# A change to a kernel

A Trainium2 kernel in raw Bass. Each change is traced through the code before it is run; then its result is given, and at the end why.

## The inputs

From the reference program:

~~~python
D_MODEL = 1024
BATCH = 1
SEQ = 512
DEPTH = 1
D_MIX = D_MODEL
D_A = D_MIX // 2
D_B = D_MIX - D_A
CHUNK = 128
H_A = 4
HD_A = D_A // H_A
H_B = 4
HD_B = D_B // H_B
CONV_W = 31
D_FF = 4 * D_MODEL
IN_COLS = 2 * D_A + 2 * D_B
EPS = 1e-6
HEAD_DIM = 64
DSA_HEADS = 8
DIFF_HEADS = 4
DIFF_DIM = 64
IDX_HEADS = 8
IDX_DIM = 64
TOPK_MAX = 256
D_FF_2 = 4 * D_MODEL
ROPE_THETA = 10000.0
Q_BLOCK = 128
NEG = -1e30
DSA_W = DSA_HEADS * HEAD_DIM
DIFF_W = DIFF_HEADS * 2 * DIFF_DIM
MIX_W = DSA_W + DIFF_W
IN_SIZES = (DSA_W, DSA_W, DSA_W,
            IDX_HEADS * IDX_DIM, IDX_DIM, IDX_HEADS,
            DIFF_W, DIFF_W, DIFF_W)
IN_COLS_2 = int(sum(IN_SIZES))
SPLIT_POINTS = tuple(int(v) for v in np.cumsum(IN_SIZES)[:-1])
f32 = jnp.float32
_drawn_inputs = setup_inputs
def setup_inputs(seed=0):
    out = dict(first_inputs(seed))
    for name, value in second_inputs(seed + 1).items():
        if name != "x":
            out[name + "_2"] = value
    return out
def setup_inputs(seed=0):
    import zlib
    import numpy as np
    out = dict(_drawn_inputs(seed))
    spreads = {}
    factors = {'sgu_ln_g': 9.54,
     'sgu_ln_b': 23.607,
     'conv_ln_b': 3.391,
     'g_post_mix_2': 3.989,
     'g_pre_mlp_2': 12.617,
     'g_post_mlp_2': 45.136,
     'g_diff_sub_2': 12.129,
     'lambda_q1_2': 43.528,
     'lambda_k1_2': 200.0,
     'lambda_q2_2': 2.781,
     'sgu_b': 3.059}
    for name, (base, spread) in spreads.items():
        noise = np.random.default_rng([zlib.crc32(name.encode()), seed]).standard_normal(out[name].shape)
        drawn = base * np.exp(spread * noise) if base else spread * noise
        out[name] = __import__('jax').numpy.asarray(drawn.astype(out[name].dtype))
    for name, factor in factors.items():
        out[name] = (out[name] * factor).astype(out[name].dtype)
    return out
~~~

## The kernel

This version passes the check below. Parts that the changes do not touch are left out, as marked.

~~~python
from contextlib import ExitStack
import math
import numpy as np
import concourse.bass as bass
from concourse import mybir
F32 = mybir.dt.float32
F32R = mybir.dt.float32r
ALU = mybir.AluOpType
ACT = mybir.ActivationFunctionType
P = 128
D = 1024
S = 512
KT = D // P
TB = S // P
# ... lines 15 to 29 left out
LAM_INIT = 0.8 - 0.6 * math.exp(0.0)
# ... lines 31 to 34 left out
Q = S // 2
EARLY = slice(0, Q)
LATE = slice(Q, S)
# ... lines 38 to 67 left out
PIECES = {19: 1, 20: 1, 21: 1, 27: 2, 30: 2, 31: 2, 32: 2}
# ... lines 69 to 79 left out
def pieces_at(n):
    if n < min(PIECES):
        return range(0)
    first = sum(PIECES.get(m, 3) for m in range(min(PIECES), n))
# ... lines 84 to 108 left out
PAIR_RUNS = ((C_FF1 + PLAIN, PLAIN, FH // 2 - PLAIN // 2), (C_FF1 + 2 * FH, FH, FH // 2),
# ... lines 110 to 113 left out
def pairs_of(run):
    first = sum(count for _, _, count in PAIR_RUNS[:run])
    return range(first, first + PAIR_RUNS[run][2])
def run_of(p):
    return next(run for run in range(len(PAIR_RUNS)) if p in pairs_of(run))
# ... lines 119 to 124 left out
def slot_of(p, role):
    first, _, count = PAIR_RUNS[run_of(p)]
    return (first + 2 * count + role) % SLOTS
def free_at(p, role):
    first = PAIR_RUNS[run_of(p)][0]
# ... lines 130 to 134 left out
def build(nc, a):
    ctx = ExitStack()
    with ctx:
# ... lines 138 to 171 left out
        sq = [sb(f"sq{i}", [P, S]) for i in range(2)]
        sd = sb("sd", [P, 8])
        totals = sb("totals", [P, TB])
# ... lines 175 to 197 left out
        nlam = sb("nlam", [P, 8])
# ... lines 199 to 231 left out
        t_sides = [at("t_sides0", [P, 2, 2, 4, Q], F32R, behind), at("t_sides1", [P, 2, 2, 4, Q], F32R, tmp_at)]
# ... lines 233 to 243 left out
        relus = [sq[0], sq[1], tmb[2], tmp[3]]
        kept = [tmb[0], tmb[1], rb, vd[:, 2]]
        assert behind + 16384 <= nc.sbuf_usable_end, (behind + 16384, nc.sbuf_usable_end)
        bank = [ctx.enter_context(nc.psum_tensor(f"bank{i}", [P, S], F32)) for i in range(8)]
        NB = bank[7]
        sq_bank = [bank[6], bank[3]]
        conv_acc = [bank[5], bank[6]]
        tap_products = [tmb[0], tmb[1], ss, sq[0]]
# ... lines 252 to 254 left out
        DVE_TAPS = [(j, t) for j, t in taps_in_turn if j not in STARTED or t >= first_tap[j] + 2]
        turn_of = {jt: i for i, jt in enumerate(DVE_TAPS)}
# ... lines 257 to 263 stand in the diff
            sem("cols_loaded"), sem("rows_loaded"), sem("sguw_loaded"), sem("tables_loaded"))
        raw_loaded = [sem(f"raw_loaded{i}") for i in range(SLOTS)]
        high_ready, split_ready, chunk_done = sem("high_ready"), sem("split_ready"), sem("chunk_done")
# ... lines 267 to 269 left out
        sums_done, totals_ready, sd_ready, rn_ready, bc_done, bc_used = (
            sem("sums_done"), sem("totals_ready"), sem("sd_ready"), sem("rn_ready"), sem("bc_done"), sem("bc_used"))
        xh_ready, xl_ready, sq_ready, sq_added = sem("xh_ready"), sem("xl_ready"), sem("sq_ready"), sem("sq_added")
        x1_ready, part_done, conv_pool = sem("x1_ready"), sem("part_done"), sem("conv_pool")
        x1_kept, tap_ready, first_even_done = sem("x1_kept"), sem("tap_ready"), sem("first_even_done")
        evacuated, down_out = sem("evacuated"), sem("down_out")
# ... lines 276 to 287 left out
        square_ready, uh_ready, ul_ready = sem("square_ready"), sem("uh_ready"), sem("ul_ready")
        scaled_part, t_made, t_rounded, t_ready = (
            sem("scaled_part"), sem("t_made"), sem("t_rounded"), sem("t_ready"))
# ... lines 291 to 305 left out
        lam_exp, eps_scaled = sem("lam_exp"), sem("eps_scaled")
# ... lines 307 to 317 left out
        def pair_buffer(p, i):
            j = 2 * (place_in(p) % 2) + i
            return (sq[0], sq[1], ss, pair_buffer3[run_of(p)])[j][:]
        def first_product(p):
            return first_products[run_of(p)][:]
        def second_sum(p):
# ... lines 324 to 329 stand in the diff
            return ap.rearrange("p (half n) -> p n half", half=2)
        def by_token(ap):
            return ap.rearrange("p (n half) -> p half n", half=2)
        def two(ap):
            return ap.rearrange("p (half n) -> p half n", half=2)
        def quarters(ap, i):
            return two(ap)[:, :, P * i:P * i + P]
        block = ctx.enter_context(nc.Block())
        @block.sync
        def _(sp):
# ... lines 340 to 374 left out
            def load_behind_pairs(run):
                first, last = chunk_of(pairs_of(run)[0]), chunk_of(pairs_of(run)[-1]) + 2
                for n in range(first + SLOTS, last + SLOTS):
                    sp.wait_ge(sum_made, 4 * (pairs_of(run)[0] + (n - SLOTS - first) // 2 + 1))
# ... lines 379 to 407 left out
        def _(pool):
# ... lines 409 to 429 left out
            for i in range(4):
# ... lines 431 to 438 left out
                nc.gpsimd.tensor_tensor(wl[0][:, quarter], raw[0][:, quarter], wh[0][:, quarter].bitcast(F32),
                                        ALU.subtract).then_inc(half_split if i < 3 else split_ready, 1)
# ... lines 441 to 469 left out
            def head_low2(h):
                pool.wait_ge(xh_ready, 3 * KT + h + 1)
                nc.gpsimd.tensor_tensor(xl[:, 4 + h], kept[h][:], xh[:, 4 + h].bitcast(F32), ALU.subtract
                                        ).then_inc(xl_ready, 1)
# ... lines 474 to 502 left out
            def x4_squares():
                done = 5 * KT
                pool.wait_ge(sq_ready, done + 2)
                nc.gpsimd.tensor_tensor(ss[:], sq[0][:], sq[1][:], ALU.add).then_inc(sq_added, 2)
                for k in range(2, KT):
                    pool.wait_ge(sq_ready, done + k + 1)
                    pool.wait_ge(sq_added, done + k)
                    nc.gpsimd.tensor_tensor(ss[:], ss[:], sq[k % 2][:], ALU.add).then_inc(sq_added, 1)
# ... lines 511 to 544 left out
            def split_pairs(run):
                for p in pairs_of(run):
                    split_pair(p)
                n0, f0 = chunk_of(p) + 2, tile_pair(p) + 2
                for c in range(SLOTS):
# ... lines 550 to 553 left out
                    else:
                        pool.wait_ge(chunk_done, n0)
                        pool.wait_ge(ul_ready, f0)
# ... lines 557 to 588 left out
        def _(pe):
# ... lines 590 to 643 left out
            def several(n0, banks, tiles0, between=None, evacuated_before=None, lag=0, begun=0):
                for turn in range(8 + lag * (len(banks) - 1)):
# ... lines 646 to 660 left out
                    for c, b in enumerate(banks):
# ... lines 662 to 667 left out
                        pe.wait_ge(xl_ready, tiles0 + k + 1)
                        last = mm(bank[b][:], wh[s][:, k * P:k * P + P], xl[:, k], start=False, stop=k == 7)
                        if k == 7:
                            last.then_inc(chunk_done, 1)
# ... lines 672 to 677 stand in the diff
                for t in range(TB):
                    if i in TURNED_NORMS:
                        last = nc.tensor.transpose(NB[:, t * P:t * P + P], src[:, t * P:t * P + P], ident[:])
                    else:
                        last = mm(NB[:, t:t + 1], src[:, t * P:t * P + P], inv[:, which:which + 1],
                                  start=True, stop=True)
                if src2 is not None:
                    for t in range(TB):
                        last = mm(NB[:, 4 + t:5 + t], src2[:, t * P:t * P + P], inv[:, which:which + 1],
                                  start=True, stop=True)
                last.then_inc(sums_done, 1)
            def head_sums(h):
                at = 4 * (h % 2)
                if h == 0:
                    pe.wait_ge(bc_used, 8)
                elif h == 2:
                    pe.wait_ge(bc_used, 10)
# ... lines 695 to 701 left out
            def norm_sums_last(i, count):
                pe.wait_ge(bc_used, i)
                mean = inv[:, 0:1].to_broadcast([P, P])
                pe.wait_ge(sq_added, count - 1)
# ... lines 706 to 717 left out
            def norm_spread(i):
                pe.wait_ge(rn_ready, i + 1)
                r = rn1[:] if i == 6 else rn[:, 4:8] if i in (9, 11) else rn[:, 0:4]
                spread(NB, r).then_inc(bc_done, 1)
# ... lines 722 to 735 left out
            def mix_weight_sums():
                pe.wait_ge(sguw_masked, 1)
                pe.wait_ge(bc_used, 1)
                mm(NB[:], ones[:], sguw[:].rearrange("p a b -> p (a b)"), start=True, stop=True).then_inc(mix_sums, 1)
# ... lines 740 to 745 left out
            def first_chunk():
                for k in range(KT):
# ... lines 748 to 755 left out
                    pe.wait_ge(xl_ready, k + 1)
# ... lines 757 to 834 left out
            def out1_last(o):
# ... lines 836 to 841 left out
                if o >= 4:
                    pe.wait_ge(xl_ready, KT + o - 3)
# ... lines 844 to 849 left out
            for o in range(8):
                out1_highs(o, range(3, 4) if o < 2 else range(4))
                out1_lows(o)
                if o == 0:
                    norm_sums(2, sq[1], 1, head_sq, 2)
# ... lines 855 to 858 left out
                if o == 5:
                    norm_sums(3, sq[0], 1, head_sq, 3)
# ... lines 861 to 865 left out
            norm_sums(4, sq[1], 1, head_sq, 4)
# ... lines 867 to 869 left out
            for o in range(4, 8):
                out1_heads(o, range(3))
# ... lines 872 to 878 stand in the diff
                if c0 == C_FF2:
                    high_halves(c0, range(together), xl0, e0 - 4)
                several(c0, range(together), xl0, between, evacuated_before=e0 - 4, begun=c0 == C_FF2)
                pe.wait_ge(xl_ready, xl0 + KT)
                for c in range(together, PLAIN):
                    pe.wait_ge(split_ready, c0 + c + 1)
                    pe.wait_ge(evacuated, e0 + c - 3)
                    hooks = {0: lambda: feed_norm(i, squares)} if c == PLAIN - 1 else {}
                    chunk_transposed((c0 + c) % SLOTS, bank[c % 4][:], xh, xl, hooks=hooks)
            def product(out, slot, part, mh, ml):
                for k in range(4):
                    ks = slice(512 * part + k * P, 512 * part + k * P + P)
                    last = three(out, wh[slot][:, ks], wl[slot][:, ks], mh(k), ml(k), k == 0, k == 3)
                return last
            def pair(p):
                n, run = chunk_of(p), run_of(p)
# ... lines 895 to 899 left out
                if alone:
                    pe.wait_ge(evacuated, e - 2)
                    if run == 3:
                        pe.wait_ge(down_out, 16 + TB + 1)
                else:
                    pe.wait_ge(part_added, 5 * p - 3)
                product(out[0], slot[0], 0, lambda k: xh[:, k, EARLY], lambda k: xl[:, k, EARLY]
                        ).then_inc(product_done, 1)
                if alone:
                    if run in (0, 2):
                        pe.wait_ge(t_ready, 14 if run else 6)
                    if run == 3:
                        pe.wait_ge(down_out, 16 + TB + 2)
                else:
                    pe.wait_ge(part_added, 5 * p - 2)
                product(out[1], slot[0], 1, lambda k: xh[:, 4 + k, EARLY], lambda k: xl[:, 4 + k, EARLY]
                        ).then_inc(product_done, 1)
                if run == 3 and alone:
                    pe.wait_ge(down_out, 16 + TB + 3)
                if alone and run in (0, 2):
                    pe.wait_ge(t_ready, 16 if run else 8)
# ... lines 921 to 985 left out
            def logits(i0):
                for i in range(i0, i0 + 4):
# ... lines 988 to 991 left out
                    if i == 0:
# ... lines 993 to 996 left out
                        pe.wait_ge(bc_used, 8)
# ... lines 998 to 1006 left out
            pe.wait_ge(bc_used, 7)
# ... lines 1008 to 1056 left out
            def values(n):
# ... lines 1058 to 1065 left out
                else:
# ... lines 1067 to 1069 left out
                    elif tb == 0:
                        pe.wait_ge(xl_ready, 3 * KT + 4 + h - 1)
# ... lines 1072 to 1082 left out
            def out2_part(o, k, slot, out):
                pe.wait_ge(xl_ready, 3 * KT + (k + 4) % 8 + 1)
                ws = slice(k % 4 * 256 + o % 2 * P, k % 4 * 256 + o % 2 * P + P)
                return three(out[:], wh[slot][:, ws], wl[slot][:, ws], xh[:, k], xl[:, k], k % 4 == 0, k % 4 == 3)
            def out2_piece(piece):
                o, k = divmod(piece, 4)
                n = C_OUT2 + o // 2
                if k == 0:
# ... lines 1091 to 1094 left out
                    if o == 1:
                        pe.wait_ge(xl_ready, 3 * KT + DIFF_HEADS)
# ... lines 1097 to 1111 left out
            def step(n):
                if n + 2 < TILES:
                    scores(n + 2)
                if n in SPREAD_AT and SPREAD_AT[n] < 2:
                    h = SPREAD_AT[n]
                    pe.wait_ge(bc_used, 8 + h)
# ... lines 1118 to 1162 left out
            def rows_group(n0, h, d):
# ... lines 1164 to 1166 left out
                for j in range(tail):
# ... lines 1168 to 1172 left out
                    for t in order:
                        ts = slice(t * P, t * P + P)
                        out = bank[t if d else 4 + t][:]
                        if j == d == 0:
                            if t == 0:
                                pe.wait_ge(part_added, 5 * last_pair + 3 + 2 * h)
                            elif t == 1:
                                pe.wait_ge(ul_ready, tile_pair(last_pair))
                            else:
                                pe.wait_ge(sum_ready, 4 * last_pair + 4)
                        for kk in range(2):
                            f = 2 * j + kk
                            ws = slice(kk * 512, kk * 512 + 512)
                            if d == 0 and t == 0:
                                pe.wait_ge(ul_ready, 2 * FH + h * FH + f + 1)
# ... lines 1188 to 1216 left out
        def _(act):
# ... lines 1218 to 1222 left out
            def norm_sd(i):
                if i in TURNED_NORMS:
                    act.wait_ge(totals_ready, TURNED_NORMS.index(i) + 1)
                    A(sd[:, 0:TB], totals[:], ACT.Sqrt, scale=1.0 / D, bias=eps[:, 0:1]).then_inc(sd_ready, 1)
                    return
                act.wait_ge(sums_done, i + 1)
                A(sd[:, 0:TB], NB[:, 0:TB], ACT.Sqrt, bias=eps[:, 0:1]).then_inc(sd_ready, 1)
# ... lines 1230 to 1233 left out
            def norm_rb(i, out):
                act.wait_ge(bc_done, i + 1)
                A(out[:], NB[:], ACT.Copy).then_inc(bc_used, 1)
            squares = [0]
            def square(src, scale=1.0):
                i = squares[0]
                if i >= 2:
                    act.wait_ge(sq_added, i - 1)
                A(sq[i % 2][:], src, ACT.Square, scale=scale).then_inc(sq_ready, 1)
# ... lines 1243 to 1253 left out
            for k in range(KT):
                if k >= 2:
                    act.wait_ge(sq_added, k - 1)
# ... lines 1257 to 1266 left out
            def head_in(h):
                act.wait_ge(centered, h + 1)
                if h >= 2:
                    act.wait_ge(bc_used, h)
                    act.wait_ge(sums_done, h)
                A(sq[h % 2][:], bank[4][:], ACT.Square).then_inc(head_sq, 1)
                A(cm[:, h % 2], bank[4][:], ACT.Copy).then_inc(cm_ready, 1)
            def head_out(h):
                act.wait_ge(bc_used, h + 2)
# ... lines 1276 to 1358 left out
            for k in range(KT):
                act.wait_ge(x1_ready, k + 1)
                A(two(xh[:, k]), by_token(x1_bank[k % 4][:]), ACT.Copy, scale=col("norm2", k)).then_inc(xh_ready, 1)
                A(two(x[:, k]), by_token(x1_bank[k % 4][:]), ACT.Copy).then_inc(x1_kept, 1)
                act.wait_ge(x1_kept, k + 1)
                square(x[:, k])
# ... lines 1365 to 1375 stand in the diff
                act.wait_ge(sum_made, 4 * p + made)
                if place_in(p) == 0:
# ... lines 1378 to 1380 left out
                A(wh[slot_of(p, role)][:, 512 * part:512 * part + 512], bank[7 - made % 2][:], ACT.Copy
                  ).then_inc(sum_rounded, 1)
            def keep_product(p):
# ... lines 1384 to 1386 left out
                A(two(first_product(p)), by_token(product_bank(p, 0)), ACT.Copy).then_inc(product_kept, 1)
            def raise_tile(p, i):
                f = tile_pair(p) + i
                act.wait_ge(evacuated, evacuations(f) + 1)
                A(pair_buffer(p, i), pair_buffer(p, i), ACT.Relu).then_inc(raised, 1)
                act.wait_ge(raised, 2 * p + i + 1)
                A(uh[:, f % FH], pair_buffer(p, i), ACT.Square).then_inc(uh_ready, 1)
            def square_tile(p, i):
                f = tile_pair(p) + i
# ... lines 1396 to 1426 stand in the diff
                keep_product(pairs_of(run)[0])
                for p in pairs_of(run):
                    if place_in(p):
                        square_tile(p - 1, 1)
                    if p < pairs_of(run)[-1]:
                        for i in range(4):
                            sum_round(p + 1, i)
                        keep_product(p + 1)
                    raise_tile(p, 0)
# ... lines 1436 to 1443 stand in the diff
            for i in range(4):
                sum_round(pairs_of(1)[0], i)
# ... lines 1446 to 1460 left out
            A(nlam[:, 2:4], nlam[:, 0:2], ACT.Exp).then_inc(lam_exp, 1)
# ... lines 1462 to 1480 left out
            def relu(i0):
                for i in range(i0, i0 + 4):
# ... lines 1483 to 1486 left out
                    else:
                        act.wait_ge(sq_added, 4 * KT)
                    A(relus[i % 4][:, 0:N], bank[4 + i % 4][:, 0:N], ACT.Relu).then_inc(relu_out, 1)
# ... lines 1490 to 1529 left out
            def keep_output(h):
# ... lines 1531 to 1538 left out
                A(sq[h % 2][:], kept[h][:], ACT.Square).then_inc(head_sq, 1)
            def head_roots(n):
                act.wait_ge(sums_done, n // 8 * 2 + 7)
                A(sd[:, 0:8], NB[:, 0:8], ACT.Sqrt).then_inc(sd_ready, 1)
            def head_high(h):
                act.wait_ge(chunk_done, C_OUT2)
                act.wait_ge(bc_used, 9 + h)
                A(xh[:, 4 + h], kept[h][:] if h < 2 else NB[:], ACT.Copy).then_inc(xh_ready, 1)
            def step(n):
# ... lines 1548 to 1558 left out
                for piece in pieces_at(n):
                    o, k = divmod(piece, 4)
                    if k == 3:
# ... lines 1562 to 1565 left out
                        A(two(ym[:, o]), by_token(bank[(2, 7)[o % 2]][:]), ACT.Copy).then_inc(evacuated, 1)
# ... lines 1567 to 1577 left out
            for k in range(KT):
                if k == KT - 1:
                    act.wait_ge(half_evacuated, 1)
                    act.wait_ge(sq_added, squares[0] - 1)
                    A(sq[squares[0] % 2][:, EARLY], ym[:, k, EARLY], ACT.Square).then_inc(half_square, 1)
                    act.wait_ge(evacuated, E_OUT2 + 8 + k + 1)
                    A(sq[squares[0] % 2][:, LATE], ym[:, k, LATE], ACT.Square).then_inc(sq_ready, 1)
# ... lines 1585 to 1592 left out
            def keep_x4(k):
                act.wait_ge(xl_ready, 4 * KT + k + 1)
# ... lines 1595 to 1610 left out
                    keep_x4(k - 1)
                    act.wait_ge(x4_kept, k)
                    square(x[:, k - 1])
# ... lines 1614 to 1620 stand in the diff
                act.wait_ge(x4_turned, k + 1)
                for b in range(4):
                    act.dma_start(x4_rows.rearrange("t (c j) d -> j (t c) d", j=32)[:, :, k * P + 32 * b:k * P + 32 * b + 32],
# ... lines 1624 to 1657 left out
        def _(dve):
            V = nc.vector
            chain = [0]
            def link(ins):
                chain[0] += 1
                ins.then_inc(dve_chain, 1)
                dve.wait_ge(dve_chain, chain[0])
# ... lines 1665 to 1668 left out
            def add_square(acc, first, out=None):
                i = squares[0]
                dve.wait_ge(sq_ready, i + 1)
                if first:
                    V.tensor_copy(acc[:], sq[i % 2][:]).then_inc(sq_added, 1)
                else:
                    dve.wait_ge(sq_added, i)
                    V.tensor_tensor((acc if out is None else out)[:], acc[:], sq[i % 2][:], ALU.add).then_inc(sq_added, 1)
                squares[0] += 1
            def low_part(k, src, gain):
                dve.wait_ge(xh_ready, lows[0] + 1)
                V.scalar_tensor_tensor(out=two(xl[:, k]), in0=src, scalar=gain, in1=two(xh[:, k].bitcast(F32)),
                                       op0=ALU.mult, op1=ALU.subtract).then_inc(xl_ready, 1)
                lows[0] += 1
            def low_of(k, src):
                dve.wait_ge(xh_ready, lows[0] + 1)
                V.tensor_tensor(xl[:, k], src, xh[:, k].bitcast(F32), ALU.subtract).then_inc(xl_ready, 1)
                lows[0] += 1
            def lam_products():
                link(mul(tmp[0][:, 0:HD], rows[:, ROW_LAM:ROW_LAM + HD], rows[:, ROW_LAM + HD:ROW_LAM + 2 * HD]))
                V.reduce_sum(nlam[:, 0:1], tmp[0][:, 0:HD], mybir.AxisListType.X).then_inc(lam_dots, 1)
                link(mul(tmp[1][:, 0:HD], rows[:, ROW_LAM + 2 * HD:ROW_LAM + 3 * HD], rows[:, ROW_LAM + 3 * HD:]))
                V.reduce_sum(nlam[:, 1:2], tmp[1][:, 0:HD], mybir.AxisListType.X).then_inc(lam_dots, 1)
# ... lines 1692 to 1698 stand in the diff
                if i:
                    dve.wait_ge(bc_done, i)
                V.reciprocal(rn[:, 0:TB], sd[:, 0:TB]).then_inc(rn_ready, 1)
                if keep is not None:
                    dve.wait_ge(rn_ready, i + 1)
                    link(V.tensor_copy(keep[:], rn[:, 0:TB]))
# ... lines 1705 to 1707 left out
            for k in range(KT):
                low_part(k, two(x[:, k]), col("norm1", k))
            for k in range(KT):
                dve.wait_ge(sq_ready, k + 1)
                if k == 0:
                    V.tensor_copy(ss[:], sq_bank[0][:]).then_inc(sq_added, 1)
                else:
                    dve.wait_ge(sq_added, k)
                    V.tensor_tensor(ss[:], sq_bank[k % 2][:], ss[:], ALU.add).then_inc(sq_added, 1)
# ... lines 1717 to 1720 left out
            dve.wait_ge(bc_used, 1)
            def value(j):
                dve.wait_ge(chunk_done, C_GLU + 2 * j + 1)
                mul(two(gpad[:, j, PAD:]), by_token(bank[(2 * j) % 4][:]), two(rb[:])).then_inc(evacuated, 1)
            def gate(j):
                dve.wait_ge(chunk_done, C_GLU + 2 * j + 2)
                mul(two(tmp[j][:]), by_token(bank[(2 * j + 1) % 4][:]), two(rb[:])).then_inc(evacuated, 1)
# ... lines 1728 to 1731 left out
            def conv(taps):
                for i in range(steps[0], steps[0] + taps):
# ... lines 1734 to 1749 left out
                    else:
                        out = (conv_o if t % 2 else conv_a)[:, j % 2] if t >= TAPS - 2 else acc
                        ins = V.scalar_tensor_tensor(out=out, in0=src, scalar=w, in1=acc, op0=ALU.mult, op1=ALU.add)
                    ins.then_inc(conv_step, 1)
                steps[0] += taps
            def u_scale(j):
# ... lines 1756 to 1761 left out
                mul(two(tmp[j % 2][:]), by_token(bank[j % 4][:]), two(rb[:])).then_inc(evacuated, 1)
            def head_scale(h):
# ... lines 1764 to 1766 left out
                mul(tmp[2 + h % 2][:], cm[:, h % 2], NB[:]).then_inc(bc_used, 1)
# ... lines 1768 to 1800 left out
            def gated_low(h):
                dve.wait_ge(mixa_high, h + 1)
                V.tensor_tensor(ul[:, h], bank[h][:], uh[:, h].bitcast(F32), ALU.subtract).then_inc(mixa_low, 1)
            def out1_first(k):
# ... lines 1805 to 1808 left out
                V.tensor_tensor(two(x[:, k]), by_token(bank[k % 4][:]), two(x[:, k]), ALU.add).then_inc(evacuated, 1)
            def out1_heads(k):
# ... lines 1811 to 1817 left out
                V.tensor_tensor(two(x[:, k]), by_token(bank[k % 4][:]), two(x[:, k]), ALU.add).then_inc(evacuated, 1)
            def out1_last(k):
# ... lines 1820 to 1826 left out
                V.tensor_tensor(out, out, two(x[:, k]), ALU.add).then_inc(x1_ready, 1)
# ... lines 1828 to 1907 left out
            def x1_low(k):
                dve.wait_ge(x1_kept, k + 1)
                low_part(k, by_token(x1_bank[k % 4][:]), col("norm2", k))
            def x1_square(k):
                i = squares[0]
                dve.wait_ge(sq_ready, i + 1)
                if k == 0:
                    V.tensor_copy(NB[:], sq[i % 2][:]).then_inc(sq_added, 1)
                else:
                    dve.wait_ge(sq_added, i)
                    V.tensor_tensor(NB[:] if k < KT - 1 else ss[:], sq[i % 2][:], NB[:], ALU.add).then_inc(sq_added, 1)
# ... lines 1919 to 1924 left out
                x1_low(k)
                x1_square(k)
# ... lines 1927 to 1933 stand in the diff
                                           ).then_inc(t_made, 1)
# ... lines 1935 to 1941 stand in the diff
                    scaled_less(t1, first[:, LATE], g1, t1)
                    scaled_less(t3, first[:, LATE], g1, t3)
                    dve.wait_ge(t_made, 4 * k + 1)
                    scaled_less(t2, second[:, LATE], g2, t1)
                    dve.wait_ge(t_made, 4 * k + 3)
                    scaled_less(t4, second[:, EARLY], g2, t2)
# ... lines 1948 to 1953 left out
            def weight_sums_first(p):
# ... lines 1955 to 1962 left out
                V.tensor_tensor(bank[7][:], bank[6][:], ra[:, 0:512], ALU.subtract).then_inc(sum_made, 1)
            def weight_sums_last(p):
                ra, rbw = raws(p)
                dve.wait_ge(sum_ready, 4 * p + 2)
                V.tensor_tensor(bank[6][:], ra[:, 512:], bank[7][:], ALU.subtract).then_inc(sum_made, 1)
                V.tensor_tensor(bank[7][:], bank[7][:], rbw[:, 512:], ALU.subtract).then_inc(sum_made, 1)
            def weight_rest(p, i):
                role, part, made = ((1, 1, 2), (1, 0, 1), (2, 0, 4), (2, 1, 3))[i]
# ... lines 1971 to 1975 left out
            def first_corner(p):
                dve.wait_ge(product_done, 6 * p + 2)
                dve.wait_ge(product_kept, p + 1)
                if place_in(p) == 0:
                    dve.wait_ge(ul_ready, tile_pair(p) - 1)
                V.tensor_tensor(two(pair_buffer(p, 0)[:, EARLY]), by_token(product_bank(p, 1)), two(first_product(p)), ALU.add
                                ).then_inc(part_added, 1)
            def second_product(p):
                dve.wait_ge(product_done, 6 * p + 3)
                V.tensor_tensor(two(second_sum(p)), by_token(product_bank(p, 2)), two(first_product(p)), ALU.add).then_inc(part_added, 1)
# ... lines 1986 to 1990 left out
            def seventh_product(p):
                dve.wait_ge(product_done, 6 * p + 5)
                if place_in(p) == 0:
                    dve.wait_ge(ul_ready, tile_pair(p))
# ... lines 1995 to 1997 left out
                V.tensor_tensor(two(pair_buffer(p, 1)[:, LATE]), by_token(product_bank(p, 4)), two(pair_buffer(p, 0)[:, LATE]), ALU.add
                                ).then_inc(part_added, 1)
            def third_product(p):
                dve.wait_ge(product_done, 6 * p + 6)
                dve.wait_ge(part_added, 5 * p + 5)
                out = two(pair_buffer(p, 0)[:, LATE])
                V.tensor_tensor(out, by_token(product_bank(p, 5)), out, ALU.add).then_inc(evacuated, 1)
            def fourth_product(p):
                dve.wait_ge(chunk_done, chunk_of(p) + 2)
                dve.wait_ge(part_added, 5 * p + 4)
                out = two(pair_buffer(p, 1)[:, EARLY])
                V.tensor_tensor(out, by_token(product_bank(p, 6)), out, ALU.add).then_inc(evacuated, 1)
            def rest_of_tile(f, src):
                dve.wait_ge(square_ready, f + 1)
                V.tensor_tensor(ul[:, f % FH], src, uh[:, f % FH].bitcast(F32), ALU.subtract).then_inc(ul_ready, 1)
            def scaled_down(k, n0, done0):
                dve.wait_ge(chunk_done, n0 + 2 * k + 2)
                down = by_token(bank[4 + k % 2][:])
                link(mul(down, down, two(rb[:])))
# ... lines 2017 to 2046 stand in the diff
                weight_rest(p, 1)
                weight_sums_last(p)
                rest(4)
                norm_factor(norm)
# ... lines 2051 to 2053 left out
            def pair_run(run):
                pairs = pairs_of(run)
                for p in pairs:
                    following = p < pairs[-1]
                    first_corner(p)
                    if following:
                        weight_sums_first(p + 1)
                    second_product(p)
                    if place_in(p):
                        rest_of_tile(tile_pair(p - 1) + 1, bank[square_bank(p - 1)][:])
                    fifth_product(p)
                    if following:
                        weight_rest(p + 1, 0)
                        weight_rest(p + 1, 1)
                    seventh_product(p)
                    if following:
                        weight_sums_last(p + 1)
                    third_product(p)
                    if following:
                        weight_rest(p + 1, 2)
                    fourth_product(p)
                    if following:
                        weight_rest(p + 1, 3)
                    rest_of_tile(tile_pair(p), bank[square_bank(p)][:])
                rest_of_tile(tile_pair(p) + 1, bank[square_bank(p)][:])
            plain_run(C_FF1, 5, 0, pairs_of(0)[0], "norm2")
            pair_run(0)
            dve.wait_ge(bc_used, 6)
# ... lines 2082 to 2116 left out
            mul(cosr[:], cosr[:], NB[:]).then_inc(tables_scaled, 1)
            mul(sinr[:], sinr[:], NB[:]).then_inc(tables_scaled, 1)
# ... lines 2119 to 2121 left out
            b0 = bank[0]
# ... lines 2123 to 2128 left out
            dve.wait_ge(bc_used, 7)
            V.scalar_tensor_tensor(out=two(tmp[3][64:96, :]), in0=by_token(b0[64:96, :]), scalar=IDX_SCALE, in1=two(rb[64:96, :]),
                                   op0=ALU.mult, op1=ALU.mult).then_inc(evacuated, 1)
            def rope_first(g, n, first):
# ... lines 2133 to 2138 left out
                mul(two(tmp[0][:, cs]), by_token(first[:, cs]), two(cosr[:, cs])).then_inc(rope_step, 1)
                mul(two(tmb[3][:, cs]), by_token(first[:, cs]), two(sinr[:, cs])).then_inc(evacuated, 1)
            def rope_second(g, n, second):
                dve.wait_ge(chunk_done, n + 2)
                cs = rope_tokens(g)
                mul(two(tmp[1][:, cs]), by_token(second[:, cs]), two(sinr[:, cs])).then_inc(rope_step, 1)
                mul(two(tmp[2][:, cs]), by_token(second[:, cs]), two(cosr[:, cs])).then_inc(evacuated, 1)
            def rope_even(g):
# ... lines 2147 to 2150 left out
                V.tensor_tensor(ropey[:, g % 2, 0, cs], tmp[0][:, cs], tmp[1][:, cs], ALU.subtract).then_inc(rope_step, 1)
# ... lines 2152 to 2163 left out
            def index_scores(i0):
                for i in range(i0, i0 + 4):
# ... lines 2166 to 2172 left out
                    else:
                        dve.wait_ge(score_step, i)
                        ins = V.scalar_tensor_tensor(out=work[:, tb, 0:N], in0=relus[i % 4][:, 0:N], scalar=w,
# ... lines 2176 to 2187 left out
            def top_replace():
                for q in range(3):
                    N = (q + 2) * P
                    dve.wait_ge(top_step, marks[0] + q + 1)
                    V.match_replace(work[:, q + 1, 0:N], max8[:, q], work[:, q + 1, 0:N], TAKEN
                                    ).then_inc(top_step, 1)
                marks[0] += 6
# ... lines 2195 to 2201 left out
            def x3_scale(k):
                if k == 0:
                    dve.wait_ge(bc_used, 8)
# ... lines 2205 to 2215 left out
            index_scores(16)
            index_scores(20)
            early_rope(5)
# ... lines 2219 to 2227 stand in the diff
                m = mask[:, S - N:] if diff or tb == 0 else work[:, tb, 0:N]
                if n >= 3:
                    dve.wait_ge(turned, turns_to(n - 3))
# ... lines 2231 to 2236 left out
            def normalise(n):
# ... lines 2238 to 2244 left out
                if diff:
# ... lines 2246 to 2251 left out
                    if tb == TB - 1:
                        totals = sums0[:, n - 3:n + 1]
                        V.scalar_tensor_tensor(out=scaled_eps[:, n - 3:n + 1], in0=totals, scalar=EPS, in1=totals,
                                               op0=ALU.mult, op1=ALU.mult).then_inc(eps_scaled, 1)
                else:
                    for e in range(2):
                        p = probs[slot + e][:, 0:N]
                        dve.wait_ge(exp_done, 2 * n + e + 1)
                        link(V.reciprocal(soft[:, f + e:f + e + 1], soft[:, 8 + slot + e:9 + slot + e]))
# ... lines 2261 to 2265 left out
            def head_low(h):
                if h == 2:
                    dve.wait_ge(xl_ready, 3 * KT + 2)
                    lows[0] += 2
                dve.wait_ge(xh_ready, lows[0] + 1)
                V.tensor_tensor(xl[:, 4 + h], NB[:], xh[:, 4 + h].bitcast(F32), ALU.subtract).then_inc(xl_ready, 1)
                lows[0] += 1
            def step(n):
# ... lines 2274 to 2276 left out
                    head_low(2)
                if n == 21:
# ... lines 2279 to 2285 stand in the diff
                if n == 17:
                    qk_second(9)
# ... lines 2288 to 2296 left out
                if n in SPREAD_AT:
                    h = SPREAD_AT[n]
                    dve.wait_ge(bc_done, 9 + h)
                    V.scalar_tensor_tensor(out=kept[h][:] if h < 2 else NB[:], in0=kept[h][:], scalar=diff_gain[:],
                                           in1=NB[:], op0=ALU.mult, op1=ALU.mult).then_inc(bc_used, 1)
# ... lines 2302 to 2307 left out
                rope_second(g, C_QK + 2 * g - 12, bank[QK_BANKS[2 * g - 11]])
            def qk_join(g):
# ... lines 2310 to 2317 stand in the diff
                    qk_second({2: 6, 6: 7, 10: 8}[n])
                if n in (3, 7, 11):
# ... lines 2320 to 2326 left out
            for k in range(KT):
# ... lines 2328 to 2331 left out
                if k < KT - 1:
                    V.tensor_tensor(two(ym[:, k]), by_token(bank[OUT2_BANKS[k % 4]][:]), two(ym[:, k]), ALU.add).then_inc(evacuated, 1)
                else:
                    for i, (half, added) in enumerate(((EARLY, half_evacuated), (LATE, evacuated))):
# ... lines 2336 to 2342 left out
            dve.sem_inc(sq_added, 1)
            squares[0] += 1
            def x4_first():
# ... lines 2346 to 2348 left out
                mul(early, quarters(ym[:, 0], 0), quarters(NB[:], 0)).then_inc(y_scaled, 1)
                mul(late, quarters(ym[:, 0], 1), quarters(NB[:], 1)).then_inc(y_scaled, 1)
# ... lines 2351 to 2355 left out
            def x4_scale(k):
# ... lines 2357 to 2359 left out
                mul(x4_bank[k % 3][:], ym[:, k], NB[:]).then_inc(y_scaled if k < KT - 1 else bc_used, 1)
            def x4_sum(k):
# ... lines 2362 to 2365 left out
                else:
                    dve.wait_ge(bc_used, 13)
                V.tensor_tensor(out, out, x[:, k], ALU.add).then_inc(x4_ready, 1)
            def x4_low(k):
                if k:
                    low_part(k, two(x4_bank[k % 3][:]), col("pre_mlp", k))
                    return
                for i, (wait, src, signal) in enumerate(((x4_half_high, x4_bank[0], x4_half_low),
                                                         (xh_ready, bank[3], xl_ready))):
                    dve.wait_ge(wait, lows[0] + 1 if i else 1)
                    V.scalar_tensor_tensor(out=quarters(xl[:, 0], i), in0=quarters(src[:], i), scalar=col("pre_mlp", 0),
                                           in1=quarters(xh[:, 0].bitcast(F32), i), op0=ALU.mult, op1=ALU.subtract
# ... lines 2378 to 2383 left out
            for k in range(1, KT):
                if k < KT - 1:
                    x4_scale(k + 1)
                    x4_sum(k + 1)
# ... lines 2388 to 2399 stand in the diff
                else:
                    dve.wait_ge(chunk_done, n0 + 8)
# ... lines 2402 to 2410 left out
            first = pairs_of(3)[0]
            dve.wait_ge(down_out, 16 + TB)
            weight_sums_first(first)
            weight_rest(first, 0)
            weight_rest(first, 1)
            weight_sums_last(first)
            weight_rest(first, 2)
# ... lines 2418 to 2456 left out
def kernel(**inputs):
# ... lines 2458 to 2461 left out
    def columns(v):
# ... lines 2463 to 2521 left out
~~~

## The check

Each version is built for the chip and then run in the instruction-level simulator with its race detector on. The run must end, and the outputs must be finite and agree with the reference within bounds. A version can fail by a data race, a semaphore race, a deadlock, NaN or inf, wrong values, a read of memory that it has not written, or a refusal by the build. The simulator fills memory that was never written with NaN and refuses most reads of bytes that still belong to an earlier tile.

## Change 1, to the kernel above

~~~diff
--- before.py
+++ after.py
@@ -257,7 +257,7 @@
         conv_end = [turn_of[j, TAPS - 1] + 1 for j in range(4)]
         x1_bank = [bank[i] for i in X1_BANKS]
         x4_bank = [bank[4], bank[5], bank[6]]
-        t_banks = [(bank[4], bank[5]), (bank[6], bank[7])]
+        t_banks = [(bank[4], bank[5]), (bank[6], bank[7])] * 2 + [(bank[6], bank[7]), (bank[4], bank[5])] * 2
         x_loaded = [sem(f"x_loaded{k}") for k in range(KT)]
         half_loaded, gain1_loaded = sem("half_loaded"), sem("gain1_loaded")
         cols_loaded, rows_loaded, sguw_loaded, tables_loaded = (
@@ -324,6 +324,8 @@
             return second_sums[run_of(p)][:]
         def product_bank(p, i):
             return bank[(7 * place_in(p) + i + FIRST_BANK[run_of(p)]) % 5][:, EARLY]
+        def norm_bank(i):
+            return bank[5 if i == 5 else 7]
         def col(name, k, n=1):
             return cols[:, COLS[name] + k:COLS[name] + k + n]
         def in_turn(ap):
@@ -672,6 +674,7 @@
                     if between is not None:
                         between(turn)
             def norm_sums(i, src, which, ready, count, src2=None):
+                NB = norm_bank(i)
                 if i >= 1:
                     pe.wait_ge(bc_used, i)
                 pe.wait_ge(ready, count)
@@ -872,7 +875,7 @@
             for o in range(4):
                 out1_last(o)
             def feed_norm(i, squares):
-                pe.wait_ge(t_ready, 16 if i == 13 else 8)
+                pe.wait_ge(t_ready, 14 if i == 13 else 6)
                 norm_sums(i, ss, 0, sq_added, squares)
             def feed_first(c0, e0, xl0, i, squares, between=None):
                 together = 3
@@ -1365,11 +1368,11 @@
             def scaled_parts(k, gain):
                 if k % 4 >= 2:
                     act.wait_ge(t_ready, 2 * k - 2)
-                for b, part, columns in zip(t_banks[k % 2], (k % 4, 4 + k % 4), (EARLY, LATE)):
+                for b, part, columns in zip(t_banks[k], (k % 4, 4 + k % 4), (EARLY, LATE)):
                     A(b[:, EARLY], x[:, part, columns], ACT.Copy, scale=col(gain, part)).then_inc(scaled_part, 1)
             def t_round(k):
                 act.wait_ge(t_made, 4 * k + 4)
-                for sides, b in zip(t_sides, t_banks[k % 2]):
+                for sides, b in zip(t_sides, t_banks[k]):
                     A(sides[:, :, 0, k % 4], two(b[:]), ACT.Copy).then_inc(t_rounded, 1)
             def sum_round(p, i):
                 role, part, made = ((1, 1, 2), (1, 0, 1), (2, 0, 4), (2, 1, 3))[i]
@@ -1396,31 +1399,42 @@
                 act.wait_ge(ul_ready, f)
                 A(bank[square_bank(p)][:], pair_buffer(p, i), ACT.Square).then_inc(square_ready, 1)
             def plain_tiles(c0, first, norm, k0, p, gain):
+                def evacuate(c):
+                    act.wait_ge(chunk_done, c0 + c + 1)
+                    act.wait_ge(ul_ready, first + c - 1) if c >= 2 else act.wait_ge(sq_added, 6 * KT if first else 2 * KT)
+                    A(two(sq[c % 2][:]), by_token(bank[c % 4][:]), ACT.Relu).then_inc(evacuated, 1)
                 def squared(c):
-                    if c >= 4:
-                        act.wait_ge(chunk_done, c0 + c + 1)
-                        act.wait_ge(ul_ready, first + c - 1)
-                        A(two(sq[c % 2][:]), by_token(bank[c % 4][:]), ACT.Relu).then_inc(evacuated, 1)
                     act.wait_ge(evacuated, evacuations(first + c) + 1)
                     A(uh[:, c], sq[c % 2][:], ACT.Square).then_inc(uh_ready, 1)
                     A(sq[c % 2][:], sq[c % 2][:], ACT.Square).then_inc(square_ready, 1)
                 scaled_parts(k0, gain)
+                if first:
+                    act.wait_ge(xl_ready, 5 * KT)
+                else:
+                    act.wait_ge(xl_ready, 2 * KT)
+                    act.wait_ge(sq_added, 2 * KT)
                 scaled_parts(k0 + 1, gain)
                 t_round(k0)
+                evacuate(0)
                 t_round(k0 + 1)
                 scaled_parts(k0 + 2, gain)
                 squared(0)
+                evacuate(1)
                 scaled_parts(k0 + 3, gain)
                 t_round(k0 + 2)
                 squared(1)
+                evacuate(2)
                 t_round(k0 + 3)
                 squared(2)
+                evacuate(3)
                 squared(3)
+                evacuate(4)
                 squared(4)
                 norm_sd(norm)
-                squared(5)
                 sum_round(p, 0)
                 sum_round(p, 1)
+                evacuate(5)
+                squared(5)
                 sum_round(p, 2)
                 sum_round(p, 3)
             def pair_tiles(run):
@@ -1436,8 +1450,7 @@
                     square_tile(p, 0)
                     raise_tile(p, 1)
                 square_tile(p, 1)
-            act.wait_ge(xl_ready, 2 * KT)
-            act.wait_ge(sq_added, 2 * KT)
+            act.wait_ge(xl_ready, KT + 6)
             plain_tiles(C_FF1, 0, 5, 0, pairs_of(0)[0], "norm2")
             pair_tiles(0)
             norm_rb(5, rb)
@@ -1614,7 +1627,8 @@
             keep_x4(KT - 1)
             act.wait_ge(x4_kept, KT)
             square(x[:, KT - 1])
-            act.wait_ge(xl_ready, 5 * KT)
+            act.wait_ge(xl_ready, 4 * KT + 6)
+            act.wait_ge(bc_used, 13)
             plain_tiles(C_FF2, 2 * FH, 13, 4, pairs_of(2)[0], "pre_mlp")
             pair_tiles(2)
             for k in range(KT):
@@ -1692,7 +1706,7 @@
                 dve.wait_ge(lam_dots, 2)
             def norm_total(i):
                 dve.wait_ge(sums_done, i + 1 if i < 7 else i)
-                V.reduce_sum(totals[:], NB[:].rearrange("p (a b) -> p a b", a=TB), mybir.AxisListType.X
+                V.reduce_sum(totals[:], norm_bank(i)[:].rearrange("p (a b) -> p a b", a=TB), mybir.AxisListType.X
                              ).then_inc(totals_ready, 1)
             def norm_factor(i, keep=None):
                 dve.wait_ge(sd_ready, i + 1 if i < 8 else i - 1)
@@ -1927,7 +1941,7 @@
             def t_sums(k, part, gain):
                 first, second = x[:, k % 4], x[:, 4 + k % 4]
                 g1, g2 = col(gain, k % 4), col(gain, 4 + k % 4)
-                b0, b1 = t_banks[k % 2]
+                b0, b1 = t_banks[k]
                 t1, t2, t3, t4 = b0[:, EARLY], b0[:, LATE], b1[:, EARLY], b1[:, LATE]
                 def scaled_less(out, src, gain, other):
                     V.scalar_tensor_tensor(out=out, in0=src, scalar=gain, in1=other, op0=ALU.mult, op1=ALU.subtract
@@ -1935,7 +1949,7 @@
                 def t_rest(i):
                     dve.wait_ge(t_rounded, 2 * k + i + 1)
                     sides = t_sides[i]
-                    V.tensor_tensor(sides[:, :, 1, k % 4], two(t_banks[k % 2][i][:]),
+                    V.tensor_tensor(sides[:, :, 1, k % 4], two(t_banks[k][i][:]),
                                     sides[:, :, 0, k % 4].bitcast(F32), ALU.subtract).then_inc(t_ready, 1)
                 if part == 0:
                     dve.wait_ge(scaled_part, 2 * k + 2)
@@ -2017,30 +2031,21 @@
                 V.tensor_tensor(two(x[:, k]), down, two(x[:, k]), ALU.add).then_inc(down_out, 1)
             def plain_run(c0, norm, k0, p, gain):
                 f0 = PAIR_RUNS[run_of(p)][1] - PLAIN
-                def evacuate(c):
-                    dve.wait_ge(chunk_done, c0 + c + 1)
-                    if c >= 2:
-                        dve.wait_ge(ul_ready, f0 + c - 1)
-                    V.tensor_scalar(two(sq[c % 2][:]), by_token(bank[c % 4][:]), 0.0, None, ALU.max).then_inc(evacuated, 1)
                 def rest(c):
                     rest_of_tile(f0 + c, sq[c % 2][:])
                 t_sums(k0, 0, gain)
                 t_sums(k0 + 1, 0, gain)
                 t_sums(k0, 1, gain)
-                dve.wait_ge(sq_added, (6 if norm == 13 else 2) * KT)
-                evacuate(0)
                 t_sums(k0 + 1, 1, gain)
                 t_sums(k0 + 2, 0, gain)
-                evacuate(1)
                 rest(0)
                 t_sums(k0 + 2, 1, gain)
                 t_sums(k0 + 3, 0, gain)
-                evacuate(2)
                 rest(1)
                 t_sums(k0 + 3, 1, gain)
                 rest(2)
-                evacuate(3)
                 norm_total(norm)
+                dve.wait_ge(t_ready, 2 * k0 + 8)
                 weight_sums_first(p)
                 rest(3)
                 weight_rest(p, 0)
@@ -2219,9 +2224,10 @@
             for _ in range(TOPK // 8 - 3):
                 top_max()
                 top_replace()
-            dve.wait_ge(lam_exp, 1)
-            link(V.tensor_tensor(nlam[:, 4:5], nlam[:, 3:4], nlam[:, 2:3], ALU.subtract))
-            link(V.tensor_scalar(nlam[:, 5:6], nlam[:, 4:5], -LAM_INIT, None, ALU.add))
+            def lam_weight():
+                dve.wait_ge(lam_exp, 1)
+                link(V.tensor_tensor(nlam[:, 4:5], nlam[:, 3:4], nlam[:, 2:3], ALU.subtract))
+                link(V.tensor_scalar(nlam[:, 5:6], nlam[:, 4:5], -LAM_INIT, None, ALU.add))
             def shift(n):
                 diff, h, tb = tile_of(n)
                 N = (tb + 1) * P
@@ -2279,7 +2285,7 @@
                     head_low(3)
                 if n in (4, 8):
                     top_max()
-                if n in (-1, 5, 9):
+                if n in (5, 9):
                     top_replace()
                 if n == 12:
                     top_mask()
@@ -2310,8 +2316,10 @@
                 rope_join(g, E_QK + 2 * g - 12)
             for n in range(-2, TILES + 1):
                 step(n)
-                if n == -2:
+                if n == -1:
+                    lam_weight()
                     top_max()
+                    top_replace()
                 if n in (0, 4, 8, 13):
                     qk_first({0: 6, 4: 7, 8: 8, 13: 9}[n])
                 if n in (2, 6, 10):
@@ -2388,12 +2396,12 @@
                 x4_low(k)
             squares[0] += KT
             plain_run(C_FF2, 13, 4, pairs_of(2)[0], "pre_mlp")
+            pair_run(2)
             dve.wait_ge(rn_ready, 14)
             link(mul(row_scale[:], rn[:, 0:TB], rn[:, 0:TB]))
             link(mul(row_weight[:], row_scale[:], row_scale[:]))
             link(V.reciprocal(row_weight[:], row_weight[:]))
             V.tensor_scalar(row_weight_mean[:], row_weight[:], 1.0 / D, None, ALU.mult).then_inc(row_scaled, 1)
-            pair_run(2)
             def rows_out(n0, done0, i):
                 if i < 3:
                     dve.wait_ge(rows_done, done0 + i + 1)
~~~

### Trace

1. The diff in order.
 - `t_banks` becomes eight entries: k=0..3 are (4,5),(6,7),(4,5),(6,7), and k=4..7 are (6,7),(4,5),(6,7),(4,5).
 - `norm_bank` puts norm 5's sums in bank 5 and the others in bank 7; `norm_sums` and `norm_total` use it.
 - `feed_norm` waits for `t_ready` 6/14 instead of 8/16.
 - `scaled_parts`, `t_round`, `t_sums` and `t_rest` index `t_banks[k]`.
 - Plain-tile evacuations 0 to 3 move from VectorE to ScalarE, and 5 is reordered there.
 - The entry waits of both plain runs change (`xl_ready`, `sq_added`, `bc_used` 13).
 - `plain_run` loses its evacuations and gains a wait on `t_ready` 2*k0+8.
 - `lam_weight`, `top_max` and `top_replace` move after step -1.
 - The `row_scale` block moves behind `pair_run(2)`.

2. Is norm 5's bank free at `t_ready` 6? Each `t_sums(k, 1)` ends with `t_rest`, two increments per k. Six means k=0,1,2 are finished. Bank 5 was last used by k=2, and k=3 works in (6,7). The transposes into bank 5 are therefore ordered, and `norm_total(5)` reads bank 5 after `sums_done`.

3. Norm 13: `t_ready` 14 means k=4,5,6 are finished. Bank 7's last t user is k=6, and k=7 is in (4,5). That closes.

4. Entry of run 2. `scaled_parts(4)` writes banks 6 and 7 after `xl_ready` 4*KT+6, which is the low parts k=0..5. Bank 6 is `x4_bank[2]`, last read by k=5. Bank 7 is read by `x4_scale(7)`, which raises `bc_used`; the new wait for 13 covers it. `scaled_parts(5)` writes (4,5) after `xl_ready` 5*KT, so lows 6 (bank 4) and 7 (bank 5) are finished. Ordered.

5. Entry of run 0. `scaled_parts(0)` writes (4,5) after `xl_ready` KT+6, leaving x1 lows 6 and 7 in `X1_BANKS[2]` and `[3]`. That list is left out, so nothing is claimed. `scaled_parts(1)` touches bank 7 after `sq_added` 2*KT, which covers the accumulator in `NB`.

6. The `sq` buffers. `evacuate(0)` and `evacuate(1)` write `sq[0]` and `sq[1]` after `sq_added` 6*KT or 2*KT, moved with them from VectorE. For c=2..5 the wait is `ul_ready` first+c-1: c=3 needs first+2, which is `rest(1)`, the last reader of `sq[1]`. `squared(c)` waits for its own evacuation. Sound.

7. Could the new ScalarE order deadlock? `evacuate(0)` needs chunk 0, which does not depend on the t sums. Chunk 5 waits for `evacuated` e0+2 and, through its hook, for `t_ready` 6 or 14. That needs `t_sums(k0+2, 1)`, which needs `t_round(k0+2)` after `evacuate(1)`: reachable. `evacuate(5)` waits for `rest(3)`, placed after `weight_sums_first`; `sum_round` 0 and 1 need those sums, not `evacuate(5)`. `rest(4)` follows `weight_sums_last`, while `squared(4)` is already issued. No cycle in the printed lines.

8. `scaled_parts(6)` waits for `t_ready` 10, the end of k=4, same banks (6,7). `scaled_parts(7)` waits for 12, the end of k=5, same banks (4,5). Both agree with the new list.

9. Weight sums write banks 6 and 7. In run 0 the last t user there is k=3, finished at `t_ready` 8; the new VectorE wait is 2*0+8. In run 2 it is 16, more than enough. Norm 13's read of bank 7 precedes them on VectorE, and the wait on `sum_made` inside `weight_sums_first`, ahead of its write of bank 7, orders the two.

10. Bank 4 has another user: the pair products, through `product_bank`, taken modulo 5. Does the unchanged wait still fit? In `pair`, product 0 follows `pe.wait_ge(evacuated, e - 2)`, and product 1 follows `pe.wait_ge(t_ready, 14 if run else 6)`. `FIRST_BANK` is left out. With six plain tiles, `e - 2` reads as tile 3 evacuated, which frees bank 3. The t wait before product 1 matches bank 4, whose last t user in the old list was k=2 or k=6, finished at 6 or 14. Product 2 then falls in bank 0. The waits thus point to banks 3, 4, 0.

11. Run 0 stays right: k=2 holds bank 4, finished at 6. In run 2 bank 4 now belongs to k=7, whose `t_rest(0)` reads it and raises `t_ready` to 15. A wait for 14 shows k=6 only, which is banks (6,7).

12. Does the evacuation wait close this? Before the change `evacuate(3)` stood on VectorE behind `t_sums(k0+3, 1)` and `rest(2)`, so `evacuated` e-2 implied that bank 4 had been released. Now it stands on ScalarE, after `t_round(7)` and `squared(2)`. Its own wait is `ul_ready` first+2, reached by `rest(1)`, which precedes `t_sums(7, 1)` on VectorE. So it orders `t_round(7)`, ScalarE's read of bank 4, but not VectorE's `t_rest(0)` with k=7. `evacuate(4)` would cover it through `rest(2)`, but that is the increment after e-2.

13. Another path? Chunk 5's hook waits for 14, and norm 13 for `sq_added`. Product 1's weights are `slot[0]`, split on GpSimd; the visible `ul_ready` wait there stands after the pair loop, and the rest is left out. The wait for 16 comes only after product 1. No printed edge joins `t_ready` 15 to product 1. The Trainium skill's PSUM page says a TensorE write and a VectorE read of one bank and quadrant must be kept apart by a semaphore. Product 0 gives time, but time is not an ordering.

14. The remaining moves. `top_max` then `top_replace` keep their order and `marks` values. `lam_weight` still runs before step 0; its diff-head consumers are partly left out. `row_scale` reads `rn`, left by norm 13, and raises `row_scaled` later; no printed line in `pair_run(2)` needs it.

15. Forecast: the strongest suspicion is run 2's first pair, where product 1 may write bank 4 while VectorE's last `t_rest` on k=7 still reads it, because the bank order was swapped and the evacuation that had covered it changed engine. The doubt lies in `FIRST_BANK` and in hidden waits of `pair`. If product 1 is elsewhere, the printed lines otherwise hold. A data race is the likelier first failure.

Verdict before the run: it fails with a data race (chance of passing: 36 in 100).

### Result

The version failed with a data race.

~~~text
PsumBankConflict: PSUM bank conflict (core 0): PE WRITE(bank4) and the earlier DVE READ(bank4) both use PSUM bank 4, partitions 0-31, and nothing orders them: the earlier instruction is DVE instruction #1064 and engine PE is only synchronized with DVE instructions through #1063.
Prior Instruction I-12517 : DVE TensorTensor wait:S[t_rounded]>=15 out=[dt.float32r@t_sides0_139_set+1792:[[4096, 128], [2048, 2], [1, 256]]] in=[dt.float32@bank4_set:[[512, 128], [1, 512]], dt.float32@t_sides0_139_set+768:[[4096, 128], [2048, 2], [1, 256]]] op=AluOpType.subtract  update:S[t_ready]++1
Current Instruction I-6358 :  PE Matmult wait:S[t_ready]>=14 out=[dt.float32@bank4_set:[[512, 128], [1, 256]]] in=[dt.float32r@xh_50_set+2048:[[4096, 128], [1, 128], [128, 2]], dt.float32r@wh1_57_set+512:[[1024, 128], [1, 128]]] start_tensor_calc=True stop_tensor_calc=False tile_size=(128, 128) tile_position=(0, 0) 
~~~

## Trying a fix

Steps 11 to 13 found it: `t_rounded` 15 is 2*7 + 0 + 1, so the VectorE read of bank 4 is `t_rest(0)` with k=7, which raises `t_ready` to 15, while TensorE's product 1 waits only for 14. That wait must become 15 in run 2.

~~~diff
--- before.py
+++ after.py
@@ -911,5 +911,5 @@
                 if alone:
                     if run in (0, 2):
-                        pe.wait_ge(t_ready, 14 if run else 6)
+                        pe.wait_ge(t_ready, 15 if run else 6)
                     if run == 3:
                         pe.wait_ge(down_out, 16 + TB + 2)
~~~

Product 1 then starts behind the last VectorE read of bank 4, and through its wait on `t_rounded` behind ScalarE's read too. VectorE reaches count 15 before `norm_total(13)` and needs no pair product for it, so no cycle arises. Run 0 keeps 6, past k=2's use of bank 4. The remaining risk is a second fault later in run 2, such as the moved `row_scale` block against left-out readers. Chance of passing: 80 in 100.

The patched version passed the check.

The pass confirms that one count more orders product 1 behind the bank's last VectorE read, and that the `row_scale` move which the forecast feared trips nothing in the check; the patched version was not run on a chip. The patch cures the fault. It gives up only the overlap of product 1 with that `t_rest(0)` and keeps the whole change. It is not the only possible place: with `e` read as in step 10, a wait for `evacuated` e - 1 before product 1 would give the order too, through `evacuate(4)` and `rest(2)`, but product 1 would then wait for more than the bank's last read. No run tested that, or one hunk alone.

## Why change 1 failed

The deciding rule is from the Trainium skill's PSUM page: accesses by two engines to one bank and quadrant need a semaphore order. Before the change k=6 held banks 4 and 5, so the wait's old count did release bank 4. A chip could be harmed too: the page describes a hardware `PSUM_COLLISION` with wrong reads. How often the two would overlap on a chip is not run.

The trace in hindsight. The forecast before the first run was right, and by the real cause. Steps 11 and 12 decided it, and they hold. Step 10 rested on the left-out `FIRST_BANK` and on a reading of `e - 2`; the message settles that product 1 writes bank 4, which makes `FIRST_BANK` 3 modulo 5 for run 2. Step 13's doubt about hidden waits is settled as well, since the message says that nothing orders the pair. Step 5 left the x1 bank list open; the patched version's pass shows no fault there in the simulator.

To carry over. When the order in which steps use PSUM banks is permuted and an evacuation moves to another engine, recompute for each later writer of a bank which step now uses it last and which semaphore count proves that step finished, including waits the diff leaves untouched.
